# A change to a kernel

A Trainium2 kernel in Tile. Each change is traced through the code before it is run; then its result is given, and at the end why.

## The inputs

From the reference program:

~~~python
D_MODEL = 1024
BATCH = 1
SEQ = 512
DEPTH = 1
PLE_DIM = 256
D_FF = 4 * D_MODEL
EPS = 1e-6
RET_HEADS = 4
RET_DK = 128
RET_DV = 256
RET_CHUNK = 128
RET_QK = RET_HEADS * RET_DK
RET_V = RET_HEADS * RET_DV
ATT_PATTERNS = ((128, 1), (512, 4), (2048, 16))
N_GROUPS = len(ATT_PATTERNS)
ATT_HEADS = 4
ATT_HD = 128
ATT_W = ATT_HEADS * ATT_HD
ROPE_THETA = 10000.0
N_BRANCH = 2
IN_SIZES = (RET_QK, RET_QK, RET_V, RET_V,
            N_GROUPS * ATT_W, N_GROUPS * ATT_W, N_GROUPS * ATT_W,
            N_BRANCH * D_MODEL)
D_IN = int(sum(IN_SIZES))
IN_OFFSETS = tuple(int(o) for o in np.cumsum(IN_SIZES)[:-1])
kernel_name = "hybrid_gated_retention_dilated_attn_block"
_drawn_inputs = setup_inputs
def setup_inputs(seed: int = 0) -> dict:
    key = jax.random.key(seed)
    ks = jax.random.split(key, 20)
    f32 = jnp.float32
    def nrm(k, shape, scale):
        return jax.random.normal(k, shape, f32) * scale
    def gain(k, shape):
        return 1.0 + 0.02 * jax.random.normal(k, shape, f32)
    return {
        "x": nrm(ks[0], (BATCH, SEQ, D_MODEL), 1.0),
        "p": nrm(ks[1], (DEPTH, BATCH, SEQ, PLE_DIM), 1.0),
        "w_in": nrm(ks[2], (DEPTH, D_MODEL, D_IN), D_MODEL ** -0.5),
        "b_gate": nrm(ks[3], (DEPTH, N_BRANCH * D_MODEL), 0.01),
        "g_mix": gain(ks[4], (DEPTH, D_MODEL)),
        "q_gain": gain(ks[5], (DEPTH, N_GROUPS, ATT_HD)),
        "k_gain": gain(ks[6], (DEPTH, N_GROUPS, ATT_HD)),
        "ret_gn": gain(ks[7], (DEPTH, RET_V)),
        "w_ret_out": nrm(ks[8], (DEPTH, RET_V, D_MODEL), RET_V ** -0.5),
        "w_att_out": nrm(ks[9], (DEPTH, ATT_W, D_MODEL), ATT_W ** -0.5),
        "w_o": nrm(ks[10], (DEPTH, D_MODEL, D_MODEL), D_MODEL ** -0.5),
        "g_mlp": gain(ks[11], (DEPTH, D_MODEL)),
        "w_up": nrm(ks[12], (DEPTH, D_MODEL, D_FF), D_MODEL ** -0.5),
        "w_down": nrm(ks[13], (DEPTH, D_FF, D_MODEL), D_FF ** -0.5),
        "g_ple": gain(ks[14], (DEPTH, D_MODEL)),
        "w_ple_proj": nrm(ks[15], (DEPTH, PLE_DIM, D_MODEL), PLE_DIM ** -0.5),
        "w_ple_gate": nrm(ks[16], (DEPTH, D_MODEL, D_MODEL), D_MODEL ** -0.5),
    }
def setup_inputs(seed=0):
    import zlib
    import numpy as np
    out = dict(_drawn_inputs(seed))
    spreads = {}
    factors = {'b_gate': 28.29,
     'g_mix': 4.202,
     'q_gain': 39.781,
     'k_gain': 39.525,
     'ret_gn': 21.755,
     'g_mlp': 12.223,
     'g_ple': 200.0,
     'p': 8.0,
     'w_ple_proj': 8.0,
     'w_ple_gate': 8.0}
    for name, (base, spread) in spreads.items():
        noise = np.random.default_rng([zlib.crc32(name.encode()), seed]).standard_normal(out[name].shape)
        drawn = base * np.exp(spread * noise) if base else spread * noise
        out[name] = __import__('jax').numpy.asarray(drawn.astype(out[name].dtype))
    for name, factor in factors.items():
        out[name] = (out[name] * factor).astype(out[name].dtype)
    return out
~~~

## The kernel

This version passes the check below. Parts that the changes do not touch are left out, as marked.

~~~python
from contextlib import ExitStack
import numpy as np
import concourse.bacc as bacc
import concourse.bass as bass
import concourse.tile as tile
from concourse import mybir
from concourse.bass_utils import run_bass_kernel_spmd
from concourse.masks import make_identity
F32 = mybir.dt.float32
F32R = mybir.dt.float32r
AF = mybir.ActivationFunctionType
ALU = mybir.AluOpType
AX = mybir.AxisListType
P = 128
S = 512
D = 1024
NT = S // P
KD = D // P
DFF = 4 * D
NF = DFF // 512
H = 4
HD = 128
NG = 3
DIL = 4
# ... lines 25 to 28 left out
SEVEN = ((1, 0), (5, 0), (1, 1), (5, 1), (2, 0), (3, 0), (3, 1), (6, 0), (6, 1), (2, 1), (7, None), (4, None))
BANK = {1: "b", 2: "a", 3: "c", 4: "b", 5: "c", 6: "b", 7: "b"}
FACTOR = {1: "B11", 2: "B21", 3: "B22", 4: "T4", 5: "T1", 6: "T2", 7: "T3"}
HALVES = ((1, 0), (1, 1), (5, 0), (5, 1)) + SEVEN[4:]
LEFT = {1: 0, 2: 1, 4: 2, 7: 3, 5: 4, 6: 5, 3: 6}
RQ, RK, RV, RG = 0, 512, 1024, 2048
AQ, AK, AV = 3072, 4608, 6144
GR, GA = 7680, 8704
def shape_constants():
# ... lines 38 to 41 left out
    rope = np.power(10000.0, (-np.arange(0, HD, 2, dtype=f) / f(HD)).astype(np.float64)).astype(f)
    cst = np.zeros((2, S, 2, HD), f)
# ... lines 44 to 55 left out
    dec = np.zeros((P, P + 2 * NT * H), f)
    dec[:, :P] = i <= j
    for h in range(H):
        past = log_g[h] * (np.arange(NT)[None] * P + i + 1)
        dec[:, P + h : P + NT * H : H] = np.exp(-past) * HD ** -0.5
        dec[:, P + NT * H + h :: H] = EPS * np.exp(-2 * past)
    turned = np.ascontiguousarray(cst[1].transpose(1, 2, 0)).reshape(2 * HD, S)
    return {"c_rot": cst.reshape(2 * S, 2 * HD), "c_turn": turned, "c_mask": mask, "c_dec": dec}
def R(ap):
    return ap.bitcast(F32R)
class Block:
    def __init__(self, ctx, tc, a):
        self.tc, self.nc, self.a = tc, tc.nc, a
        pool = lambda n, b, **k: ctx.enter_context(tc.tile_pool(name=n, bufs=b, **k))
        self.const = pool("const", 1)
# ... lines 71 to 74 left out
        self.tabp = pool("tabp", 4)
# ... lines 76 to 78 left out
        self.dram = pool("dram", 1, space=bass.MemoryType.DRAM)
        self.n = 0
        self.ev = 0
        self.clock = 0
        self.queue = []
        self.done = set()
        self.pinned = False
        self.hook = None
        self.chained, self.added = {}, {}
        self.spare = False
        self.plan, self.raws, self.loaded, self.used = [], [], [], 0
    PACE = 2
    def later(self, lag, fn, key=None):
        self.queue.append((self.clock + lag, fn, key))
    def pop(self, i):
        _, fn, key = self.queue.pop(i)
        fn()
        if key is not None:
            self.done.add(key)
    def tick(self):
        self.clock += 1
        if self.clock % self.PACE:
            return
        for _ in range(self.PACE):
            i = next((i for i, (ready, _, _) in enumerate(self.queue) if ready <= self.clock), None)
            if i is None:
                return
            self.pop(i)
    def force(self, key):
        while key not in self.done:
            self.pop(0)
    def nm(self, s):
        self.n += 1
        return f"{s}{self.n}"
    def big(self, s="b"):
        return self.bigp.tile([P, 4, 512], F32, tag="big", name=self.nm(s))
    def tmp(self, s="t"):
        return self.tmpp.tile([P, 512], F32, tag="tmp", name=self.nm(s))
    def small(self, w, s="s"):
        return self.sm.tile([P, w], F32, tag=f"sm{w}", name=self.nm(s))
    def bank(self, s="pa"):
        return self.psa.tile([P, 512], F32, tag="psa", name=self.nm(s))
    def gbank(self, s="pg"):
        return self.psg.tile([P, 512], F32, tag="psg", name=self.nm(s))
    def evac(self, out, in_, scale=None):
        self.ev ^= 1
        if self.ev or self.spare:
            self.nc.scalar.activation(out, in_, AF.Copy, **({} if scale is None else {"scale": scale}))
        elif scale is not None:
            self.nc.vector.tensor_scalar(out, in_, scale, None, op0=ALU.mult)
        else:
            self.nc.vector.tensor_copy(out, in_)
    AHEAD = 2
    def plan_rows(self, w, c0, nk, r0=0, g0=None):
        for u in range(nk // 2):
            self.plan.append((w[r0 + 256 * u : r0 + 256 * (u + 1), c0 : c0 + 512], None if g0 is None else g0 + 2 * u))
    def plan_seven(self, w, r0, c1, c2, order, vector=()):
        cols = (c1, c2)
        q = lambda i, j, u: w[r0 + 512 * i + 256 * u : r0 + 512 * i + 256 * (u + 1), cols[j] : cols[j] + 512]
        n = len(self.plan)
        units = [(FACTOR[m], v) for m, u in order for v in ((0, 1) if u is None else (u,))]
        at = lambda name, u: n + units.index((name, u))
        for name, u in units:
            if name == "T1":
                src = q(0, 1, u) if name in vector else (q(0, 1, u), q(0, 0, u))
                if name in vector:
                    self.added[at("B11", u)] = at("T1", u), at("B11", u)
            elif name == "T4" and name in vector:
                self.added[max(at("B21", u), at("T2", u))] = at("T2", u), at("B21", u)
                src = (None, at("T2", u))
            elif name[0] == "B":
                src = q(int(name[1]) - 1, int(name[2]) - 1, u)
            else:
                prev, ij = {"T2": ("T1", (1, 1)), "T3": ("B22", (0, 1)), "T4": ("T2", (1, 0))}[name]
                k = at(prev, u)
                self.chained[k] = q(*ij, u)
                src = (None, k)
            self.plan.append((src, None))
    def plan_cols(self, w, c0, nk, g0=None):
        for u in range(nk // 4):
            self.plan.append((w[512 * u : 512 * (u + 1), c0 : c0 + 256], None if g0 is None else g0 + 4 * u))
    def fetch(self, n):
        while len(self.raws) < min(len(self.plan), n):
            src, g0 = self.plan[len(self.raws)]
            add = None
            if isinstance(src, tuple):
                src, add = src[0], src[1:]
# ... lines 166 to 214 left out
    def mm3(self, ps, sh, sl, mh, ml, first, last, more=False):
        t = self.nc.tensor
        t.matmul(ps, sh, mh, start=first, stop=False, skip_group_check=more)
        t.matmul(ps, sh, ml, start=False, stop=False, skip_group_check=more)
        t.matmul(ps, sl, mh, start=False, stop=last, skip_group_check=more)
    def rows_gemm(self, act, nk, consume, group=2, need=None, halves=False, bank=None):
        banks = [None] * NT
        nu = nk // 2
        for u0 in range(0, nu, group):
            us = self.units(min(group, nu - u0))
            for t in range(NT):
                if need is not None:
                    need(t, u0)
                if u0 == 0:
                    banks[t] = (bank or self.gbank)()
                cols = [slice(0, 512)] if not (halves and t == NT - 1) else [slice(0, 256), slice(256, 512)]
                for c in cols:
                    if c.start:
                        banks[t] = self.gbank()
                    for u, (wh, wl) in enumerate(us):
                        for k in range(2):
                            kk = 2 * (u0 + u) + k
                            sh, sl = self.stat(act, kk, t)
                            self.mm3(banks[t][:, c], sh, sl, wh[:, k, c], wl[:, k, c], kk == 0, kk == nk - 1)
                        if u0 + u < nu - 1:
                            self.tick()
                    if u0 + len(us) == nu:
                        if len(cols) > 1:
                            consume(t, banks[t], c)
                        else:
                            consume(t, banks[t])
                        self.tick()
# ... lines 247 to 271 left out
    def rstd(self, ss, w, count, eps=EPS):
# ... lines 273 to 276 left out
    def split_T(self, src, t, gcol, c, dst, bank=None):
# ... lines 278 to 312 left out
    def gain_T(self, x, t, h, dst, key, lag, bank=None):
        y = x[:, h * 512 : (h + 1) * 512]
        self.later(lag, lambda: self.split_T([y], t, None, 4 * h, dst, bank), (key, t, h))
    def turn(self, x, out, goff):
        ps = self.bank("pt")
        for k in range(4):
            self.nc.tensor.transpose(ps[:, k * P : (k + 1) * P], x[:, k * P : (k + 1) * P], self.ident)
        g = self.gcol[:, goff : goff + 4].unsqueeze(2).to_broadcast([P, 4, P])
        self.nc.vector.tensor_tensor(out, ps.rearrange("p (k t) -> p k t", k=4), g, op=ALU.mult)
# ... lines 322 to 336 left out
    def setup(self):
# ... lines 338 to 341 left out
        for u in range(KD // 2):
            src, _ = self.plan[u]
            raw = self.wraw.tile([P, 1024], F32, tag="raw", name=self.nm("raw")).rearrange("p (k n) -> p k n", k=2)
            for k in range(2):
                c = slice((2 * u + k) * P, (2 * u + k + 1) * P)
                first = u == 0 and k == 0
# ... lines 348 to 369 left out
        for _ in range(WARM):
# ... lines 371 to 373 left out
    def load_tables(self):
        nc, a = self.nc, self.a
        self.rot_c = self.big("rotc")
        rc = self.rot_c.rearrange("p (s u) (v e) -> p s (u v) e", s=2, v=2)
        self.rc = rc
# ... lines 379 to 391 left out
        self.hT = self.new_act(2, "h")
# ... lines 393 to 439 left out
        self.pT = [[self.tmp(n) for _ in range(2)] for n in ("ph", "plo")]
# ... lines 441 to 470 left out
        self.r_square, self.r_minus = self.r_more[:, 0], self.r_more[:, 1]
        nc.gpsimd.tensor_tensor(self.r_square, self.r, self.r, op=ALU.mult)
# ... lines 473 to 476 left out
        self.r_free = self.tabp.tile([P, S], F32, tag="tab", name="r_free")
        self.nc.sync.dma_start(self.r_free, self.r_dram.rearrange("t c -> c t").to_broadcast([P, S]))
    def rotate(self, zn, C, Sn, out=None):
        nc = self.nc
        t1, t2 = self.tmp("ro"), self.tmp("ro")
        o = self.tmp("ro") if out is None else out
        v4 = lambda ap: ap.rearrange("p (h e) -> p h e", h=H)
        bc = lambda ap, w: ap.unsqueeze(1).to_broadcast([P, H, w])
        nc.vector.tensor_tensor(v4(t1), v4(zn), bc(C, HD), op=ALU.mult)
        for half in range(2):
            o0, i0 = half * 64, 64 - half * 64
            nc.vector.tensor_tensor(v4(t2)[:, :, o0 : o0 + 64], v4(zn)[:, :, i0 : i0 + 64],
                                    bc(Sn[:, o0 : o0 + 64], 64), op=ALU.mult)
        nc.vector.tensor_tensor(o, t1, t2, op=ALU.add)
        return o
    def heads_T(self, rots, perm, lag):
        out = self.big("hT")
        def head(h):
            ps = self.bank("ph")
            for t in range(NT):
                self.nc.tensor.transpose(ps[:, t * P : (t + 1) * P], rots[t][:, h * HD : (h + 1) * HD], self.ident)
            if perm:
                self.evac(out[:, h].rearrange("p (r l) -> p r l", r=DIL), ps.rearrange("p (l r) -> p r l", r=DIL))
            else:
                self.evac(out[:, h], ps)
        for h in range(H):
            self.later(lag, lambda h=h: head(h))
        return out
    def tables(self, g, n):
        C = self.tabp.tile([P, NT, HD], F32, tag="tab", name=self.nm("C"))
        Sn = self.tabp.tile([P, NT, HD], F32, tag="tab", name=self.nm("S"))
        for o, part, gi in ((C, 0, 2 * n), (Sn, 1, 2 * n + 1)):
            ins = self.nc.vector.tensor_tensor(
                o, self.rc[:, 0, :, part * HD : (part + 1) * HD],
                self.gains[:, g, gi].unsqueeze(1).to_broadcast([P, NT, HD]), op=ALU.mult)
            self.tc.keep_in_program_order(ins)
        return C, Sn
    def att_proj(self, g, n):
# ... lines 515 to 518 left out
        if n == 0:
            self.rq = self.const.tile([P, NT, H], F32, name=f"rq{g}")
        def consume(t, ps):
            ss, v = self.small(H, "ss"), self.small(H, "v")
            r = self.rq[:, t] if n == 0 else self.small(H, "r")
            j = self.tmp("j")
            for h in range(H):
                c = slice(h * HD, (h + 1) * HD)
                nc.scalar.activation(j[:, c], ps[:, c], AF.Square, accum_out=ss[:, h : h + 1])
            C, Sn = tabs[0]
            rots.append(self.rotate(ps, C[:, t], Sn[:, t]))
            sums.append((ss, v, r))
            if n == 0 and g:
                factor(t)
            elif n:
                factor(t)
                if t:
                    scale(t - 1)
                if t == NT - 1:
                    scale(t)
            elif t == NT - 2:
                self.token_squares(0)
            elif t == NT - 1:
                self.token_squares(2)
                self.token_factors()
                for i in range(NT):
                    factor(i)
                self.ahead(4)
        def factor(t):
            ss, v, r = sums[t]
            if n == 0:
                nc.vector.tensor_scalar(v, ss, self.floor_q[:, t : t + 1], None, op0=ALU.add)
            else:
                nc.vector.tensor_scalar(v, ss, 1.0 / HD, self.floor[:, t : t + 1], op0=ALU.mult, op1=ALU.add)
            nc.gpsimd.tensor_tensor(r, v, self.mhalf[:, :H], op=ALU.pow)
        def scale(t):
            o = rots[t].rearrange("p (h e) -> p h e", h=H)
            nc.vector.tensor_tensor(o, o, sums[t][2].unsqueeze(2).to_broadcast([P, H, HD]), op=ALU.mult)
        if lazy:
            self.first_panel(consume, lambda: tabs.append(self.tables(g, n)))
        else:
            self.rows_gemm(self.hT, KD, consume)
        if n == 0 and g:
            self.strided_factors(g)
        return self.heads_T(rots, g > 0, 16 if lazy else 12)
    def strided_factors(self, g):
        d = self.dram.tile([S, H], F32, name=f"rq_dram{g}", tag=f"rq_dram{g}")
        src, self.rq = self.rq, self.const.tile([P, NT, H], F32, name=f"rqs{g}")
# ... lines 567 to 576 stand in the diff
        sv = s[:, : nh * w].rearrange("p (h e) -> p h e", h=nh)
        nc.vector.tensor_tensor(sv, sc[:, : nh * w].rearrange("p (h e) -> p h e", h=nh),
                                mask.unsqueeze(1).to_broadcast([P, nh, w]), op=ALU.add)
        mx = self.small(nh, "mx")
        nc.vector.tensor_reduce(mx, sv, axis=AX.X, op=ALU.max)
        nc.vector.scalar_tensor_tensor(m, mx, -1.0, r, op0=ALU.mult, op1=ALU.mult)
        if past is not None:
            nc.vector.tensor_tensor(m, m, past, op=ALU.min)
        for h in range(nh):
            c = slice(h * w, (h + 1) * w)
            nc.scalar.activation(e[:, c], s[:, c], AF.Exp, bias=m[:, h : h + 1], scale=r[:, h : h + 1],
                                 accum_out=l[:, h : h + 1])
        return e
    def transpose4(self, e, out=None):
        ps = self.bank("pe")
        for k in range(4):
            self.nc.tensor.transpose(ps[:, k * P : (k + 1) * P], e[:, k * P : (k + 1) * P], self.ident)
        pT = self.tmp("pT") if out is None else out
        self.evac(pT, ps)
        return pT
    def attention(self):
        nc = self.nc
# ... lines 599 to 650 stand in the diff
            es = []
            wide = g == 0 and r > 0
            if not wide:
                sc = self.bank("sc")
                for h in range(H):
                    nc.tensor.matmul(sc[:, h * P : (h + 1) * P], qT[:, h, rs], kT[:, h, rs], start=True, stop=True)
                es.append(self.softmax(sc, P, H, self.mask[:, 128 * (g + 1) : 128 * (g + 2)], rq[:, r], m, l,
                                       None if past is None else past[:, r, 0]))
                self.es[g, r] = es[0]
            else:
                for hp in range(2):
                    sc = self.bank("sc")
                    for h in range(2):
                        nc.tensor.matmul(sc[:, h * 256 : (h + 1) * 256], qT[:, 2 * hp + h, rs],
                                         kT[:, 2 * hp + h, (r - 1) * P : (r + 1) * P], start=True, stop=True)
# ... lines 666 to 687 stand in the diff
                self.oT.append(self.big("oT"))
            oT = self.oT[0]
            po = self.bank("po")
            wide = g == 0 and r > 0
            for h in range(H):
                if wide:
# ... lines 694 to 701 stand in the diff
            pv = po.rearrange("p (h i) -> p h i", h=H)
            if g > 0:
                rs = oT[:, :, r * P : (r + 1) * P]
                nc.vector.tensor_tensor(rs, rs, pv, op=ALU.add)
            else:
# ... lines 707 to 719 stand in the diff
            self.force(("sc", g, r))
        t3 = lambda s: self.sm.tile([P, NT, H], F32, tag="sm16", name=self.nm(s))
        f, l = t3("f"), st[:, :, 1]
        nc.vector.tensor_tensor(f, st[:, :, 0], past[:, :, 0], op=ALU.subtract)
        nc.scalar.activation(f, f, AF.Exp)
        w = t3("w")
        nc.vector.tensor_tensor(w, f, past[:, :, 1], op=ALU.mult)
        nc.vector.tensor_tensor(l, l, w, op=ALU.add)
        if g == NG - 1:
            inv = t3("inv")
            nc.vector.reciprocal(inv, l)
            nc.vector.tensor_tensor(f, f, inv, op=ALU.mult)
            for r in range(NT):
                e = self.es[g, r]
                for h in range(H):
                    c = slice(h * P, (h + 1) * P)
                    nc.scalar.activation(e[:, c], e[:, c], AF.Copy, scale=inv[:, r, h : h + 1])
        wide = self.const.tile([P, H * NT], F32, name=f"wide{g}")
# ... lines 738 to 740 left out
        def turn():
            ps = self.bank("pc")
            nc.tensor.transpose(ps[: H * NT, :P], wide, self.ident)
            turned = self.turned[: H * NT]
            nc.scalar.activation(turned, ps[: H * NT, :P], AF.Copy)
            nc.scalar.dma_start(d.rearrange("a (r l) -> (a r) l", r=DIL), turned)
        def load():
            spread.append(self.big("fb"))
            for h in range(H):
                nc.scalar.dma_start(spread[0][:, h], d[h : h + 1].to_broadcast([P, S]))
        def scale():
            for h in range(H):
                o = self.oT[0][:, h]
                nc.vector.tensor_tensor(o, o, spread[0][:, h], op=ALU.mult)
        self.later(1, turn)
        self.later(4, load)
        self.later(12, scale, ("scaled", g))
    def merged_split(self, O):
        nc = self.nc
        oh, ol = self.big("oh"), self.big("ol")
        nat = lambda ap: ap.rearrange("p (l r) -> p r l", r=DIL)
        def split(h):
            self.force(("att", 2, NT - 1))
            av = O[:, h].rearrange("p (r l) -> p r l", r=DIL)
            nc.scalar.activation(R(nat(oh[:, h])), av, AF.Copy)
            nc.vector.tensor_tensor(R(nat(ol[:, h])), av, nat(oh[:, h]), op=ALU.subtract)
        for h in range(H):
            self.later(2 + h, lambda h=h: split(h), ("split", h))
        return [oh], [ol]
    def token_factors_seven(self):
        nc = self.nc
        S = {m: self.big("us").rearrange("p (s k) (h t) -> p s (k h) t", s=2, h=2) for m in (5, 7, 6, 3)}
        def load(j):
            y = self.big("xc")
# ... lines 775 to 778 left out
        def make(j, y):
            for b in range(2):
                for i in range(2):
                    k = 2 * j + i + 4 * b
                    nc.scalar.activation(y[:, 2 * b + i], y[:, 2 * b + i], AF.Copy, scale=self.gcol[:, k : k + 1])
            a11, a21, a12, a22 = (y[:, 2 * b : 2 * b + 2, c : c + 256] for b in range(2) for c in (0, 256))
            v = {m: self.tmp("ds").rearrange("p (k t) -> p k t", k=2) for m in (5, 7, 6, 3)}
# ... lines 786 to 789 left out
            for m in (5, 7, 6, 3):
                hi, lo = (S[m][:, i, 2 * j : 2 * j + 2] for i in range(2))
                nc.scalar.activation(R(hi), v[m], AF.Copy)
                nc.vector.tensor_tensor(R(lo), v[m], hi, op=ALU.subtract)
        for j in range(2):
            def step(j=j):
                y = load(j)
                self.later(5, lambda: make(j, y), ("S", j))
            self.later(1 + 12 * j, step)
        def left(m, kk, p):
            if m in S:
                c = slice(p * P, (p + 1) * P)
                return R(S[m][:, 0, kk, c]), R(S[m][:, 1, kk, c])
            k, c = {1: (kk, 0), 2: (kk + 4, 0), 4: (kk + 4, 256)}[m]
            return tuple(R(part[k // 4][:, k % 4, c + p * P : c + (p + 1) * P]) for part in self.hT)
        def moving(m, kk):
            if m in S:
                return R(S[m][:, 0, kk]), R(S[m][:, 1, kk])
            k, c = {1: (kk, 0), 2: (kk + 4, 0), 4: (kk + 4, 256)}[m]
# ... lines 809 to 828 stand in the diff
        nc.sync.dma_start(tab, self.a["c_turn"].rearrange("(c p) t -> p c t", c=2))
        nc.vector.tensor_tensor(tab, tab, self.r_free.unsqueeze(1).to_broadcast([P, 2, S]), op=ALU.mult)
        held = []
        def consume(h, ps):
            if not held:
                held.append(self.big("qT"))
            out, t = held[0], self.tmp("ro")
            nc.vector.tensor_tensor(out[:, h], ps, tab[:, 0], op=ALU.mult)
            for o, i in ((0, 64), (64, 0)):
                nc.vector.tensor_tensor(t[o : o + 64], ps[i : i + 64], tab[o : o + 64, 1], op=ALU.mult)
            nc.vector.tensor_tensor(out[:, h], out[:, h], t, op=ALU.add)
# ... lines 840 to 855 stand in the diff
            def tile(n):
                if n not in tiles:
                    tiles[n] = self.big(n)
                return tiles[n]
            def after(m, p, ps):
                if m in (5, 1, 3):
                    held[m, p] = self.tmp(f"m{m}") if m != 5 else self.tabp.tile([P, 512], F32, tag="tab", name=self.nm("m5"))
                    nc.scalar.activation(held[m, p], ps, AF.Copy)
                elif m == 2:
                    nc.vector.tensor_tensor(tile("v")[:, p], held.pop((1, p)), ps, op=ALU.add)
                elif m == 4:
                    nc.scalar.activation(tile("v")[:, 2 + p], ps, AF.Copy)
                else:
                    t, x = {6: (p, 3), 7: (2 + p, 5)}[m]
                    g, r, s = tile("G")[:, t], self.r_minus[:, t : t + 1], self.tmp("sg")
                    nc.vector.tensor_tensor(g, held.pop((x, p)), ps, op=ALU.add)
                    nc.scalar.activation(s, g, AF.Sigmoid, scale=r)
                    nc.vector.scalar_tensor_tensor(g, g, r, s, op0=ALU.mult, op1=ALU.mult)
            self.seven_products(left, after)
            A.append(self.big("A"))
            for hh in range(2):
                self.ret_head(2 * pr + hh, (qT, kT, kd), tile("v"), tile("G"), inner, eps, A)
        return A
    def ret_head(self, h, qk, v, G, inner, eps, A):
        nc = self.nc
        qT, kT, kd = qk
        c = slice((h % 2) * 256, (h % 2) * 256 + 256)
        hs = slice(h * HD, (h + 1) * HD)
        sT, st = [], []
        def scores():
            sc = self.bank("rs")
            for n in range(NT):
                i = slice(n * P, (n + 1) * P)
                nc.tensor.matmul(sc[:, i], kT[:, h, i], qT[:, h, i], start=True, stop=True)
            t = self.tmp("rsT")
            v4 = lambda ap: ap.rearrange("p (n i) -> p n i", n=NT)
            nc.vector.tensor_tensor(v4(t), v4(sc), inner.unsqueeze(1).to_broadcast([P, NT, P]), op=ALU.mult)
            sT.append(t)
        def state(n):
            ps = self.bank("kv")[:, :256]
            nc.tensor.matmul(ps, kd[:, n, hs], v[:, n, c], start=True, stop=True)
            s = self.tmp("st")[:, :256]
            if n == 0:
                nc.scalar.activation(s, ps, AF.Copy)
            else:
                nc.vector.tensor_tensor(s, st[-1], ps, op=ALU.add)
            st.append(s)
        pair = {}
        def values(i):
            y = self.bank("ry")[:, :256]
            r = slice(i * P, (i + 1) * P)
            nc.tensor.matmul(y, sT[0][:, r], v[:, i, c], start=True, stop=i == 0)
            if i:
                nc.tensor.matmul(y, qT[:, h, r], st[i - 1], start=False, stop=True)
            n, m = i // 2, i % 2
            if not m:
                pair[n] = self.tmp("At"), self.small(2, "ss"), self.small(2, "v"), self.small(2, "r")
            At, ss = pair[n][:2]
            nc.scalar.activation(At[:, 256 * m : 256 * (m + 1)], y, AF.Copy)
            nc.scalar.activation(y, y, AF.Square, accum_out=ss[:, m : m + 1])
            if m:
                self.later(1, lambda: means(n))
        def means(n):
            _, ss, u, r = pair[n]
# ... lines 920 to 922 left out
        def scale(n):
# ... lines 924 to 928 left out
        def turn(n):
            At = pair.pop(n)[0]
            ps = self.bank("pt")
            for k in range(4):
                nc.tensor.transpose(ps[:, k * P : (k + 1) * P], At[:, k * P : (k + 1) * P], self.ident)
            pv = ps.rearrange("p (i k t) -> p k i t", i=2, k=2)
            for k in range(2):
                kk = 2 * h + k
                out = A[h // 2][:, kk % 4, 256 * n : 256 * (n + 1)].rearrange("p (i t) -> p i t", i=2)
                nc.scalar.activation(out, pv[:, k], AF.Copy, scale=self.gcol[:, 8 + kk : 9 + kk])
# ... lines 939 to 948 left out
    def gates(self, bo, sink, banks):
        nc = self.nc
        held = {}
        v = lambda ap: ap.rearrange("p (k t) -> p k t", k=2)
        def after(m, p, ps):
            if m in (1, 3, 5):
                held[m, p] = self.tmp("g") if m != 5 else self.tabp.tile([P, 512], F32, tag="tab", name=self.nm("g5"))
# ... lines 956 to 967 left out
    def mix(self, A):
# ... lines 969 to 999 left out
        U, held, loaded = [[None] * 4, [None] * 4], {}, {}
# ... lines 1001 to 1048 left out
    def seven_products(self, left, after, order=SEVEN, turned="", before={}):
# ... lines 1050 to 1052 left out
        for i, (m, half) in enumerate(order):
# ... lines 1054 to 1056 left out
            for p, u in [(p, u) for p in range(2) for u in ((0, 1) if half is None else (half,))]:
# ... lines 1058 to 1061 left out
                for n, k in [(n, k) for n in range(2 if turned else 1) for k in range(2)]:
                    first, last, more = u == 0 and n == 0 and k == 0 and b not in begun, u == 1 and k == 1, b in begun
# ... lines 1064 to 1073 left out
    def seven_gemm(self, left, xs, f, ready, order=SEVEN, before={}):
# ... lines 1075 to 1084 left out
        self.seven_products(left, after, order, before=before)
    def slots(self):
# ... lines 1087 to 1096 left out
    def up_products(self, h2):
        nc = self.nc
        U, split = self.slots()
        held, before = {}, {}
        v = lambda ap: ap.rearrange("p (k t) -> p k t", k=2)
        def after(m, p, ps):
            k = slice(2 * p, 2 * p + 2)
            if m in (1, 3, 5):
                held[m, p] = self.tmp("r") if m != 5 else self.tabp.tile([P, 512], F32, tag="tab", name=self.nm("r5"))
# ... lines 1106 to 1131 left out
    def tail(self, mx):
# ... lines 1133 to 1136 left out
        v2 = self.const.tile([P, NT], F32, name="v2")
# ... lines 1138 to 1145 left out
        every, turned = slice(0, 4), {}
# ... lines 1147 to 1159 left out
        def ready(t, j):
            def step():
                c = slice(P * (t % 2), P * (t % 2 + 1))
                self.turn(xs[t][:, 512 * j : 512 * (j + 1)], zq[t // 2][:, j, :, c], 40 + 4 * j)
                i = t // 2, j
                turned[i] = turned.get(i, 0) + 1
                if turned[i] == 2:
                    self.later(5 if i == (1, 1) else 0, lambda: quarter(*i), ("q", i))
            self.later(3, step)
            if (t, j) == (3, 0):
                self.embed_split()
        def mix_left(m, kk, p):
            c = slice(LEFT[m] * 256 + p * P, LEFT[m] * 256 + (p + 1) * P)
            return (R(mx[i][kk].rearrange("p a b -> p (a b)")[:, c]) for i in range(2))
        with self.tc.manual_schedule(engines={nc.scalar.engine, nc.vector.engine}):
            self.AHEAD = 3
            self.seven_gemm(mix_left, xs, one, ready)
            self.embed()
            for m in (3, 6, 4):
                if m == 3:
                    self.force(("q", (1, 1)))
                self.force(("h2", m))
        for t in range(NT):
            self.mean_squares(xs[t], 4 + 5 * t, lambda mean, t=t: (mean(v2[:, t : t + 1]), self.done.add(("v2", t))))
        h3 = None
        for f in range(NF // 2):
            U, before = self.up_products(h2)
            if f == 0:
                for t in range(NT):
                    self.force(("v2", t))
                nc.vector.reciprocal(f2[:, :NT], v2)
                nc.vector.tensor_scalar(f2[:, NT:], f2[:, :NT], -1.0, None, op0=ALU.mult)
            ready = None
            if f == NF // 2 - 1:
                h3 = self.new_act(2, "h3")
                halves = [0] * NT
                def ready(t, j):
                    self.gain_T(xs[t], t, j, h3, "h3", 3)
                    halves[t] += 1
                    if halves[t] == 2:
                        self.mean_squares(xs[t], 3, lambda mean: factor(t, mean))
# ... lines 1201 to 1209 left out
            self.seven_gemm(lambda m, kk, p: (R(U[m][:, 0, kk, c(p)]), R(U[m][:, 1, kk, c(p)])), xs, f2, ready, HALVES, before)
        pp = [self.big("pp") for _ in range(2)]
# ... lines 1212 to 1215 left out
        for half in range(2):
            def need(t, u0):
                self.force(("h3", t, 0 if u0 < 2 and half == 0 else 1))
            def fin(t, ps, i=slice(0, 512)):
                s, o = self.tmp("fs"), self.tmp("fo")
                c = slice(half * 512 + i.start, half * 512 + i.stop)
                nc.scalar.activation(s[:, i], ps[:, i], AF.Sigmoid, scale=r3[:, t : t + 1])
                nc.vector.tensor_tensor(o[:, i], s[:, i], pp[half][:, t, i], op=ALU.mult)
                nc.vector.tensor_tensor(s[:, i], o[:, i], xs[t][:, c], op=ALU.add)
                nc.sync.dma_start(out[t * P : (t + 1) * P, c], s[:, i])
            self.rows_gemm(h3, KD, fin, need=need, group=GG[half], halves=half == 1)
# ... lines 1227 to 1242 stand in the diff
        self.plan_seven(a["w_o"][0], 0, 512, 0, SEVEN)
        for half in range(2):
            self.plan_rows(a["w_ple_proj"][0], 512 * half, 2)
        for f in range(NF // 2):
            self.plan_seven(a["w_up"][0], 0, 1024 * f + 512, 1024 * f, HALVES, ("T1",))
            self.plan_seven(a["w_down"][0], 1024 * f, 512, 0, HALVES, ("T1",))
        for half in range(2):
            self.plan_rows(a["w_ple_gate"][0], 512 * half, KD, g0=32)
    def run(self):
        self.w_in = self.a["w_in"][0]
        self.make_plan()
# ... lines 1254 to 1261 stand in the diff
def kernel(**inputs):
    nc = bacc.Bacc("TRN2", target_bir_lowering=False, num_devices=1, dynamic_dma_scratch_size=4096)
    data = {n: np.ascontiguousarray(inputs[n]) for n in _INS}
    data.update(shape_constants())
    qk = []
    for n in ("q_gain", "k_gain"):
        g = inputs[n][0].reshape(NG, 2, HD // 2)
        qk += [g.reshape(NG, HD), g[:, ::-1].reshape(NG, HD)]
    data["rot_gains"] = np.ascontiguousarray(np.stack(qk, 1).reshape(1, -1))
    data["x_cols"] = np.ascontiguousarray(inputs["x"][0].T)
    data["p_cols"] = np.ascontiguousarray(inputs["p"][0, 0].T)
# ... lines 1273 to 1284 left out
~~~

## The check

Each version is built for the chip and then run in the instruction-level simulator with its race detector on. The run must end, and the outputs must be finite and agree with the reference within bounds. A version can fail by a data race, a semaphore race, a deadlock, NaN or inf, wrong values, a read of memory that it has not written, or a refusal by the build. The simulator fills memory that was never written with NaN and refuses most reads of bytes that still belong to an earlier tile. Tile gives a tile its slot at its first write; tiles of one tag take their slots in the order in which the code first writes them, while other ready work may be reordered; a deadlock over slots is found when the kernel is built. The race detector takes semaphore waits and drains, with what follows from them, as order. Queue order serves between TensorE's matmuls and transposes, except in the row-tile case below; on another engine it does not order a compute instruction's write after an earlier compute instruction's read, whatever the distance. It also counts as data races, when nothing orders them, two engines on one PSUM bank and 32-partition quadrant, reads included; two matmuls from different row tiles of one tiling mode into one bank and quadrant; and two Pool instructions in which different Q7 cores both read or both write the same 16 partitions, the cores being counted from each operand's start partition. A wait on an engine's compute instruction covers its earlier compute instructions. Most reads of SBUF or PSUM bytes last written under another tensor's name are refused, padding included.

## Change 1, to the kernel above

~~~diff
--- before.py
+++ after.py
@@ -567,10 +567,6 @@
         dst = self.rq.rearrange("p r h -> p (r h)")
         self.later(4, lambda: self.nc.scalar.dma_start(d.rearrange("(t p) h -> p t h", p=P), src))
         self.later(8, lambda: self.nc.scalar.dma_start(dst, d.rearrange("(l r) h -> l (r h)", r=DIL)))
-    def v_proj(self):
-        v = self.big("v")
-        self.rows_gemm(self.hT, KD, lambda t, ps: self.evac(v[:, t], ps, self.r[:, t : t + 1]))
-        return v
     def softmax(self, sc, w, nh, mask, r, m, l, past=None):
         nc = self.nc
         s, e = self.tmp("sm"), self.tmp("se")
@@ -599,52 +595,72 @@
         with self.tc.manual_schedule(engines={nc.scalar.engine, nc.vector.engine}):
             qk = self.att_proj(0, 0), self.att_proj(0, 1)
         nc.sync.dma_start(self.mask, self.a["c_mask"])
-        self.left = self.token_factors_seven()
-        v0 = self.v_proj()
         self.gain_rows(1, NG)
         self.rot_rows(1)
-        first = self.scores(0, *qk, None, v0, 2)
-        qk = [self.att_proj(1, 0)]
-        strided = self.to_strided(first)
-        qk.append(self.att_proj(1, 1))
-        pT = self.big("pT")
-        past = self.scores(1, *qk, strided, held=pT)
-        self.later(22, lambda: self.rescale(1, strided, past), ("past", 1))
-        v1, v2 = self.values_seven()
-        values = self.weigh_values(1, v1, pT)
+        self.spare = True
+        self.left = self.token_factors_seven()
+        rq = self.rq
+        qk1 = self.att_proj(1, 0), self.att_proj(1, 1)
+        pT = [self.big("pT") for _ in range(2)]
+        first, turned = self.scores(0, *qk, rq, None, pT)
+        strided = self.const.tile([P, NT, 2, H], F32, name="st0p")
+        self.later(10, lambda: self.to_strided(first, strided))
+        past, turned1 = self.scores(1, *qk1, self.rq, strided, None, 18)
+        self.later(24, lambda: self.rescale(1, strided, past), ("past", 1))
+        v0, v1 = self.values_seven((self.r, self.r_minus))
+        for g, v, pTs, lag in ((0, v0, turned, 2), (1, v1, turned1, 8)):
+            values = self.weigh_values(g, v, pTs)
+            for r in range(NT):
+                self.later(lag, lambda r=r, values=values: values(r), ("att", g, r))
+        qk = self.att_proj(2, 0), self.att_proj(2, 1)
+        last, turned = self.scores(2, *qk, self.rq, past, None, 14)
+        self.later(21, lambda: self.rescale(2, past, last), ("past", 2))
+        dec, kdec = self.decays()
+        kd, v2 = self.values_seven((None, self.r_minus), self.ret_keys(kdec))
+        values = self.weigh_values(2, v2, turned)
         for r in range(NT):
-            self.force(("pT", 1, r))
-            self.later(8, lambda r=r: values(r), ("att", 1, r))
-        qk = self.att_proj(2, 0), self.att_proj(2, 1)
-        self.spare = True
-        last = self.scores(2, *qk, past, v2)
-        self.later(21, lambda: self.rescale(2, past, last), ("past", 2))
-    def values_seven(self):
+            self.later(5, lambda r=r, values=values: values(r), ("att", 2, r))
+        return dec, kd
+    def values_seven(self, scale, ready=None):
         nc = self.nc
         for j in range(2):
             self.force(("S", j))
-        v, held = [self.big("v") for _ in range(2)], {}
+        held, out = {}, {}
+        def tile(n):
+            if n not in out:
+                out[n] = self.big("v")
+            return out[n]
         def after(m, p, ps):
             t = p if m in (1, 2, 3, 6) else 2 + p
-            r = (self.r if m in (1, 2, 4) else self.r_minus)[:, t : t + 1]
+            main = m in (1, 2, 4)
+            r = scale[0 if main else 1]
+            by = {} if r is None else dict(scale=r[:, t : t + 1])
+            if main:
+                o = tile(0)[:, t]
+            elif m in (3, 5):
+                o = self.tmp("m3") if m == 3 else self.tabp.tile([P, 512], F32, tag="tab", name=self.nm("m5"))
+                held[{3: 6, 5: 7}[m], p] = o
+            else:
+                o = held.pop((m, p))
             if m in (1, 3, 5, 4):
-                o = self.tmp(f"m{m}") if m != 5 else self.tabp.tile([P, 512], F32, tag="tab", name=self.nm("m5"))
-                nc.scalar.activation(o, ps, AF.Copy, scale=r)
-                held[m, p] = o
+                nc.scalar.activation(o, ps, AF.Copy, **by)
+            elif r is None:
+                nc.vector.tensor_tensor(o, o, ps, op=ALU.add)
             else:
-                o = held.pop(({2: 1, 6: 3, 7: 5}[m], p))
-                nc.vector.scalar_tensor_tensor(o, ps, r, o, op0=ALU.mult, op1=ALU.add)
-            if m in (2, 4, 6, 7):
-                dst = v[0 if m in (6, 7) else 1]
+                nc.vector.scalar_tensor_tensor(o, ps, r[:, t : t + 1], o, op0=ALU.mult, op1=ALU.add)
+            if m in (6, 7):
                 for q in range(DIL):
-                    nc.sync.dma_start(dst[32 * t : 32 * (t + 1), q], o[q : P : DIL])
+                    nc.sync.dma_start(tile(1)[32 * t : 32 * (t + 1), q], o[q : P : DIL])
+            if m in (2, 4) and ready is not None:
+                ready(t, o)
         self.seven_products(self.left, after)
-        return v
-    def scores(self, g, qT, kT, past, v=None, lag=14, held=None):
+        return tile(0), tile(1)
+    def scores(self, g, qT, kT, rq, past, held=None, lag=2):
         nc = self.nc
         st = self.const.tile([P, NT, 2, H], F32, name=f"st{g}")
-        pTs, rq = [[] for _ in range(NT)], self.rq
+        pTs = [[] for _ in range(NT)]
         self.es = {}
+        slots = None if held is None else [b[:, i] for b in held for i in range(4)]
         def block(r):
             m, l = st[:, r, 0], st[:, r, 1]
             rs = slice(r * P, (r + 1) * P)
@@ -666,22 +682,22 @@
                     hs = slice(2 * hp, 2 * hp + 2)
                     es.append(self.softmax(sc, 256, 2, self.mask[:, 0:256], rq[:, r, hs], m[:, hs], l[:, hs]))
             for e in es:
-                out = None if held is None else held[:, r]
-                self.later(8 if g < 2 else 11, lambda e=e: turn(e, r, out), ("pT", g, r))
-            if v is not None:
-                self.later(15 if g < 2 else 18, lambda: values(r), ("att", g, r))
-        def turn(e, r, out):
+                self.later((5, 8, 11)[g], lambda e=e: turn(e, r), ("pT", g, r))
+        def turn(e, r):
             if g == 2:
                 self.force(("past", 2))
+            if g == 1 and not self.pT1:
+                self.pT1.append(self.big("pT"))
+            out = slots.pop(0) if slots else self.pT1[0][:, r] if g == 1 else None
             pTs[r].append(self.transpose4(e, out))
-        if v is not None:
-            values = self.weigh_values(g, v, pTs)
         for r in range(NT):
             self.later(lag, lambda r=r: block(r), ("sc", g, r))
-        return st
+        return st, pTs
     def weigh_values(self, g, v, pTs):
         nc = self.nc
         def values(r):
+            while len(pTs[r]) < (2 if g == 0 and r > 0 else 1):
+                self.force(("pT", g, r))
             if g:
                 self.force(("scaled", g))
             if not self.oT:
@@ -694,8 +710,7 @@
                     blocks = [(r - 1 + b, pTs[r][h // 2][:, (2 * (h % 2) + b) * P : (2 * (h % 2) + b + 1) * P])
                               for b in range(2)]
                 else:
-                    pT = pTs[r][0] if isinstance(pTs, list) else pTs[:, r]
-                    blocks = [(r, pT[:, h * P : (h + 1) * P])]
+                    blocks = [(r, pTs[r][0][:, h * P : (h + 1) * P])]
                 for b, (vt, pt) in enumerate(blocks):
                     nc.tensor.matmul(po[:, h * P : (h + 1) * P], v[:, vt, h * HD : (h + 1) * HD], pt,
                                      start=b == 0, stop=b == len(blocks) - 1)
@@ -707,13 +722,13 @@
                 ov = oT.rearrange("p h (q a l) -> p h q a l", q=DIL, a=NT)
                 self.evac(ov[:, :, :, r], pv.rearrange("p h (l q) -> p h q l", q=DIL))
         return values
-    def to_strided(self, st):
-        nc = self.nc
+    def to_strided(self, st, out):
+        nc = self.nc
+        for r in range(NT):
+            self.force(("sc", 0, r))
         d = self.dram.tile([S, 2 * H], F32, name="st_dram", tag="st_dram")
-        nc.sync.dma_start(d.rearrange("(a u) c -> u a c", u=P), st.rearrange("p a k h -> p a (k h)"))
-        out = self.const.tile([P, NT, 2, H], F32, name="st0p")
-        nc.sync.dma_start(out.rearrange("p r k h -> p (r k h)"), d.rearrange("(l r) c -> l (r c)", r=DIL))
-        return out
+        nc.scalar.dma_start(d.rearrange("(a u) c -> u a c", u=P), st.rearrange("p a k h -> p a (k h)"))
+        self.later(3, lambda: nc.scalar.dma_start(out.rearrange("p r k h -> p (r k h)"), d.rearrange("(l r) c -> l (r c)", r=DIL)))
     def rescale(self, g, past, st):
         nc = self.nc
         for r in range(NT):
@@ -809,20 +824,22 @@
             return tuple(R(part[k // 4][:, k % 4, c : c + 256]) for part in self.hT)
         self.moving = moving
         return left
-    def ret_proj(self, scale):
-        nc = self.nc
-        held = []
-        def consume(t, ps):
-            if not held:
-                held.append(self.big("kd"))
-            kd = held[0]
+    def decays(self):
+        nc = self.nc
+        dec = self.tabp.tile([P, P + 2 * NT * H], F32, tag="tab", name="dec")
+        nc.sync.dma_start(dec, self.a["c_dec"])
+        kdec = dec[:, P : P + NT * H].rearrange("p (t h) -> p t h", t=NT)
+        nc.vector.tensor_tensor(kdec, kdec, self.r_square.unsqueeze(2).to_broadcast([P, NT, H]), op=ALU.mult)
+        return dec, kdec
+    def ret_keys(self, kdec):
+        nc = self.nc
+        def turn(t, k):
             z = self.tmp("rz")
             for h in range(H):
                 c = slice(h * HD, (h + 1) * HD)
-                nc.scalar.activation(z[:, c], ps[:, c], AF.Copy, scale=scale[:, t, h : h + 1])
-            self.rotate(z, self.rc[:, 1, t, :HD], self.rc[:, 1, t, HD:], kd[:, t])
-        self.rows_gemm(self.hT, KD, consume)
-        return self.heads_T([held[0][:, t] for t in range(NT)], False, 14), held[0]
+                nc.scalar.activation(z[:, c], k[:, c], AF.Copy, scale=kdec[:, t, h : h + 1])
+            self.rotate(z, self.rc[:, 1, t, :HD], self.rc[:, 1, t, HD:], k)
+        return lambda t, k: self.later(4, lambda: turn(t, k), ("kd", t))
     def ret_cols(self):
         nc = self.nc
         tab = self.rc[:, 0].rearrange("p u e -> p (u e)").rearrange("p (c t) -> p c t", c=2)
@@ -840,16 +857,14 @@
         for c in range(2):
             self.cols_gemm(self.hT, KD, lambda n, ps: consume(2 * c + n, ps))
         return held[0]
-    def retention(self, left):
-        nc = self.nc
-        dec = self.tabp.tile([P, P + 2 * NT * H], F32, tag="tab", name="dec")
-        nc.sync.dma_start(dec, self.a["c_dec"])
-        t3 = lambda ap: ap.rearrange("p (t h) -> p t h", t=NT)
-        inner, kdec, eps = dec[:, :P], t3(dec[:, P : P + NT * H]), t3(dec[:, P + NT * H :])
-        nc.vector.tensor_tensor(kdec, kdec, self.r_square.unsqueeze(2).to_broadcast([P, NT, H]), op=ALU.mult)
+    def retention(self, dec, kd):
+        nc, left = self.nc, self.left
+        inner, eps = dec[:, :P], dec[:, P + NT * H :].rearrange("p (t h) -> p t h", t=NT)
         self.spread_factors()
         qT = self.ret_cols()
-        kT, kd = self.ret_proj(kdec)
+        for t in range(NT):
+            self.force(("kd", t))
+        kT = self.heads_T([kd[:, t] for t in range(NT)], False, 6)
         A = []
         for pr in range(2):
             tiles, held = {}, {}
@@ -1227,16 +1242,14 @@
         order.__exit__(None, None, None)
     def make_plan(self):
         a, w = self.a, self.w_in
+        pairs = {1: (AV, AV + 512), 2: (RK, AV + 1024)}
         for g in range(NG):
             for c in (AQ, AK):
                 self.plan_rows(w, c + 512 * g, KD)
-            if g == 0:
-                self.plan_rows(w, AV, KD)
-            elif g == 1:
-                self.plan_seven(w, 0, AV + 1024, AV + 512, SEVEN, ("T1", "T4"))
+            if g:
+                self.plan_seven(w, 0, *pairs[g], SEVEN, ("T1",))
         for c in range(2):
             self.plan_cols(w, RQ + 256 * c, KD)
-        self.plan_rows(w, RK, KD)
         for c in (0, 512):
             self.plan_seven(w, 0, RV + c, RG + c, SEVEN, ("T1", "T4"))
         self.plan_mix()
@@ -1254,8 +1267,8 @@
         self.setup()
         self.oT = []
         self.turned = self.const.tile([P, P], F32, name="turned")
-        self.attention()
-        mx = self.mix(self.retention(self.left))
+        self.pT1 = []
+        mx = self.mix(self.retention(*self.attention()))
         self.tail(mx)
         assert self.used == len(self.plan) and not self.queue
 _INS = ["x", "w_in", "w_ret_out", "w_att_out", "w_o", "w_up", "w_down", "w_ple_proj", "w_ple_gate"]
~~~

### Trace

1. Hunks in order.
 - `v_proj` goes.
 - `attention` is reordered: `gain_rows`/`rot_rows` come earlier, the group 0 scores run after both group 1 projections, two `pT` bigs are added, `st0p` is allocated in `attention`, `to_strided` becomes a queued job, and two `values_seven` calls replace one.
 - `values_seven` writes bigs `v` (main, strided), tmp `m3` and tab `m5`.
 - `scores` takes `rq` and uses slots in `pT`/`pT1`.
 - `weigh_values` forces `pT`.
 - `to_strided` moves its DMAs to the ScalarE queue, the second one behind `later(3, ...)`.
 - `decays`/`ret_keys` replace `ret_proj`.
 - `retention` takes `dec, kd`.
 - `make_plan` pairs AV with AV+512 and RK with AV+1024.
 - `run` adds `pT1`.

2. Plan order. Does consumption match? Groups 0 and 1 consume AQ and AK, then the pair (AV, AV+512), then group 2's rows, the pair (RK, AV+1024) and RQ. `attention` calls att_proj(0), att_proj(1), values_seven, att_proj(2), values_seven; `retention` then calls `ret_cols`. In the old call `c1 = AV+1024` gave the results of m in (2, 4) and `c2 = AV+512` those of (6, 7). Now `tile(0)` holds c1 and `tile(1)` holds c2, so v0, v1 and kd, v2 are bound correctly.

3. `values_seven` by hand.
 - p=0: m=1 copies into `tile(0)[:, 0]`. m=5 sets `held[7,0]` and m=2 adds into `tile(0)[:, 0]`. m=3 sets `held[6,0]`, which m=6 pops, and m=7 pops `held[7,0]`. m=4 copies into `tile(0)[:, 2]`.
 - p=1 gives t=1 and t=3.
 - With r None the add reads one SBUF and one PSUM operand, which VectorE allows. `kdec` carries `r_square` on raw keys, as the removed `ret_proj` did.
 - Every row of `tile(0)` is written before `ready` queues its rotation, and `retention` forces `("kd", t)`.

4. Tab slots. `dec`, two `m5` and `r_free` make four of `pool("tabp", 4)`. The C/Sn readers are emitted inside `consume`, so those tables release earlier. The big pool's size is in left-out lines, so no total is formed.

5. `pT` slots. Group 0 makes 1 + 2·3 = 7 turns against 8 slots. Group 1 uses `pT1[0][:, r]`, r = 0..3. Could `while len(pTs[r]) < 2: self.force(("pT", g, r))` spin, the key being set by the first of two turns? Only if `values(r)` runs before the second turn. Both turns are queued by `block`, far ahead of the values jobs if `seven_products` ticks about 28 times; its tick lines are left out, so this stays open but unlikely.

6. Removed ordering: the old `to_strided` emitted both DMAs at once, before scores(1) was queued. Who now writes `st0p` before its first read? The reader is group 1's `block`: `nc.vector.tensor_tensor(m, m, past, op=ALU.min)` with `past[:, r, 0]`. No `force` ties it to the load, so the order comes from the queue alone.

7. Let X be the clock at the end of att_proj(1,1), and take X even. The queue, in order, assuming the non-lazy lag:
 - heads_T(1,1) ×4, ready X+12
 - blocks of g=0 ×4, X+2
 - to_strided, X+10
 - blocks of g=1 ×4, X+18
 - rescale, X+24

 `tick` pops at most two jobs every two ticks and always takes the first ready job in list order. The older jobs, ready many ticks before, should be gone.

8. The run, one line per pop.
 - X+2: b0, b1, which append 1 and 2 turns ready at X+7.
 - X+4: b2, b3, which append 4 turns ready at X+9.
 - X+6: nothing is ready.
 - X+8: the turn of b0 and the first turn of b1.
 - X+10: `to_strided` and the second turn of b1. The first DMA is emitted, and the load of `st0p` is appended, ready X+13, behind the four turns of b2 and b3.
 - X+12 and X+14: the four heads.
 - X+16: two turns of b2.
 - X+18: g=1 blocks 0 and 1, which stand earlier in the list than b3's turns and the load.
 - X+20: g=1 blocks 2 and 3.
 - X+22: b3's two turns.
 - X+24: `rescale`, then the load.

 The load comes after all four readers, and after `rescale`, which reads `past` too.

9. Does another setting rescue it?
 - X odd pops at X+3, 5, 9, 11 and so on, and the g=1 blocks pop at X+19 with the load still behind b3's turns.
 - If heads had the lazy lag 16, the turns pop at X+12 and X+14, the heads at X+16 and X+18, and the blocks at X+20, still ahead of the load.
 - Any `force` pops index 0 first, and the g=1 blocks stand ahead of the load there as well.
 - By count, 4 blocks, 7 turns, 4 heads, `to_strided` and the load are 17 jobs, against 16 pop places from X+2 to X+16, two of them idle.

10. Could Tile repair the order? Its dependencies follow the instructions as traced. The reading `min` is traced first, so the later DMA is only a write after that read. `st0p` is a fresh const tile with no other writer in the printed code, so the read meets bytes that were never written.

11. Remaining places. The store of `rq` and its strided load are queued at lags 4 and 8 from att_proj(1,0), ahead of these blocks by a full projection. `rescale(1)`'s `scale` needs `self.oT[0]` from g=0 values; its timing depends on unseen ticks and comes after the finding.

12. Weighing. The early read of `st0p` is fixed by the printed queue code for either parity. The `pT` spin and the `scale` timing depend on unseen ticks. The forecast is a refused read of never-written memory in group 1's `min`; a NaN or a complaint from the builder would be the same fault seen elsewhere.

Verdict before the run: it reads memory that it has not written, or goes out of bounds (chance of passing: 13 in 100).

### Result

The version read memory that it had not written, or went out of bounds.

~~~text
RuntimeError: Attempt to read data for sbuf tensor st0p_1122 (id: 218) accessed memory that's uninitialized
~~~

## Trying a fix

Steps 6 to 10 found this fault: `st0p_1122` (id 218) is the tile whose queued load step 8 places after its readers. The repair must emit that load inside `to_strided`, which stands ahead of every group 1 block; a `force` there would pop those blocks first.

~~~diff
--- before.py
+++ after.py
@@ -729,5 +729,5 @@
         d = self.dram.tile([S, 2 * H], F32, name="st_dram", tag="st_dram")
         nc.scalar.dma_start(d.rearrange("(a u) c -> u a c", u=P), st.rearrange("p a k h -> p a (k h)"))
-        self.later(3, lambda: nc.scalar.dma_start(out.rearrange("p r k h -> p (r k h)"), d.rearrange("(l r) c -> l (r c)", r=DIL)))
+        nc.scalar.dma_start(out.rearrange("p r k h -> p (r k h)"), d.rearrange("(l r) c -> l (r c)", r=DIL))
     def rescale(self, g, past, st):
         nc = self.nc
~~~

`to_strided` precedes the group 1 blocks in the list and is ready earlier, so the load is traced before every `min`, and Tile makes it wait for the store to `d`. With 28 ticks in `seven_products`, which is likely, the group 0 values still precede `scale`. The left-out pool sizes and a tight margin between values and `scale` could still hide a second fault, but a pass is likely. Chance of passing: 81 in 100.

The patched version passed the check.

The run confirms that the load, now emitted inside `to_strided`, reaches `st0p` before group 1's `min`; the patched version was not run on a chip. This cures the fault. It gives up the lag of three ticks between store and load. The word "must" in the try was too strict: by the printed queue code, a large enough lag for the group 1 blocks and `rescale` would also let the load go first; that was not run. The forecast's 28 ticks, marked likely, rest on left-out lines; the pass does not confirm that count, nor the margin before `scale`.

## Why change 1 failed

Tile follows the code as traced: a write traced after a read cannot supply that read. `later` only appends, and `tick` pops at most two jobs on every second tick, the first ready ones in list order, so an earlier ready time alone does not ensure that a load goes ahead of readers already queued.

In the passing kernel `to_strided` emitted both DMAs before `scores(1, ...)` queued any block. The message does not name the reading instruction; `min` is the likely one. On a chip the `min`, and in the order of step 8 `rescale` too, would read whatever bytes `st0p` held before its load, so the results could be wrong; not run.

The trace in hindsight. Steps 6 to 10 decided it. The exact pops in steps 7 and 8 rest on an unseen `lazy` flag and on the queue being otherwise empty; the message confirms the tile, not those pops. The doubt in step 5 about the `while` in `values` is settled by the patched version, which keeps that loop and passes. So is step 11's `oT` timing, as far as that version goes. Step 4 left the big pool uncounted; the pass settles it.

To carry over. When an emission moves into a job queue that is scanned in list order, place the writer's job and the reader's job in that list by lag and by position, and count the pops that the ticks allow; a job appended from inside another job lands in the list behind readers already queued, and, if no reader's job calls `force` for it, runs before them only if it is popped before they are ready.
